# A change to a kernel

A Trainium2 kernel in raw Bass. Each change is traced through the code before it is run; then its result is given, and at the end why.

## The inputs

From the reference program:

~~~python
D_MODEL = 1024
BATCH = 1
SEQ = 1024
DEPTH = 1
DEC_BATCH = 8
DEC_SEQ = 4
PAST_LEN = 2048
PAGE_SIZE = 128
HEAD_DIM = 64
N_HEADS = 8
N_KV_HEADS = 2
GROUP = N_HEADS // N_KV_HEADS
ATTN_WIDTH = N_HEADS * HEAD_DIM
KV_WIDTH = N_KV_HEADS * HEAD_DIM
CMP_BLOCK = 64
CMP_HIDDEN = 128
SEL_BLOCK = CMP_BLOCK
N_SEL = 16
WINDOW = 512
WIN_QBLOCK = 128
SEL_QBLOCK = 64
ROT_DIM = HEAD_DIM // 4
ROPE_THETA = 500000.0
RNN_WIDTH = D_MODEL - ATTN_WIDTH
RNN_BLOCKS = 8
RNN_BLOCK_W = RNN_WIDTH // RNN_BLOCKS
CONV_W = 4
LRU_C = 8.0
D_FF = ((8 * D_MODEL + 3 * 256 - 1) // (3 * 256)) * 256
IN_COLS = 2 * RNN_WIDTH + ATTN_WIDTH + 6 * KV_WIDTH + 3 * N_HEADS
ATTN_SCALE = HEAD_DIM ** -0.5
EPS = 1e-6
NEG_INF = -1e30
FORCE_SCORE = 1e4
kernel_name = 'hymba_rglru_nsa_adaln_step'
~~~

The reference program's inputs, by name, type and shape:

~~~text
x_prompt: float32 [1, 1024, 1024]
x_sample: float32 [8, 4, 1024]
cache_cmp_kv: float32 [1, 160, 128, 2, 2, 64]
cache_sel_kv: float32 [1, 160, 128, 2, 2, 64]
state_win_kv: float32 [1, 8, 512, 2, 2, 64]
state_conv: float32 [1, 8, 3, 512]
state_lru_h: float32 [1, 8, 512]
page_table: int32 [8, 16]
c_prompt: float32 [1, 1024]
c_sample: float32 [8, 1024]
ln1_g: float32 [1, 1024]
ln2_g: float32 [1, 1024]
w_ada: float32 [1, 1024, 6144]
b_ada: float32 [1, 6144]
w_in: float32 [1, 1024, 2328]
conv_w: float32 [1, 4, 512]
conv_b: float32 [1, 512]
lru_wa: float32 [1, 8, 64, 64]
lru_ba: float32 [1, 512]
lru_wx: float32 [1, 8, 64, 64]
lru_bx: float32 [1, 512]
lru_lambda: float32 [1, 512]
cmp_pe: float32 [1, 2, 64, 64]
cmp_w1: float32 [1, 2, 64, 64, 128]
cmp_w2: float32 [1, 2, 128, 64]
gn_rnn: float32 [1, 512]
gn_attn: float32 [1, 512]
w_out: float32 [1, 1024, 1024]
w_gate: float32 [1, 1024, 2816]
w_up: float32 [1, 1024, 2816]
w_down: float32 [1, 2816, 1024]
final_g: float32 [1024]
~~~

## The kernel

This version passes the check below. Parts that the changes do not touch are left out, as marked.

~~~python
import math
from contextlib import ExitStack
import numpy as np
import concourse.bass as bass
from concourse import mybir
F32 = mybir.dt.float32
F32R = mybir.dt.float32r
I32 = mybir.dt.int32
ALU = mybir.AluOpType
ACT = mybir.ActivationFunctionType
AX = mybir.AxisListType.X
ds = bass.ds
P = 128
D_MODEL = 1024
SEQ = 1024
DEC_BATCH = 8
DEC_SEQ = 4
PAST_LEN = 2048
PAGE_SIZE = 128
N_PAGES = PAST_LEN // PAGE_SIZE
HEAD_DIM = 64
N_HEADS = 8
N_KV = 2
GROUP = N_HEADS // N_KV
ATTN_WIDTH = N_HEADS * HEAD_DIM
KV_WIDTH = N_KV * HEAD_DIM
# ... lines 27 to 47 left out
KR = RNN_WIDTH // P
# ... lines 49 to 51 left out
KV_COLS = 6 * KV_WIDTH
# ... lines 53 to 56 left out
NBS = PAST_LEN // BLOCK
SG = DEC_BATCH // 4
BT = DEC_BATCH // SG
QR = N_KV * DEC_SEQ * GROUP
TP = PAST_LEN // P
# ... lines 62 to 106 left out
    ct, st = np.ones((P, ROWS), f), np.zeros((P, ROWS), f)
# ... lines 108 to 143 left out
class Ctx:
# ... lines 145 to 147 left out
        self.ps = [self.psum[:, j * 512:(j + 1) * 512] for j in range(8)]
    def sems(self, names):
        made = [self.nc.alloc_semaphore(name=n) for n in names.split()]
        self.made += made
        return made
# ... lines 153 to 156 left out
def sb(nc, stack, name, shape, dt=F32):
    return stack.enter_context(nc.sbuf_tensor(name, shape, dt))
# ... lines 159 to 180 left out
def front(k, xT, x_nat, w, f_nat, mods, vec, state, cT, ident, ones, eps, page_rows, page_parts, space, w1, zt, hid, w2k, w2v, zero,
          bias, cv_st, stash_stored, ahead):
    nc, ps, d = k.nc, k.ps, k.dram
    (ident_loaded, vec_loaded, cond_loaded, state_loaded, x_loaded0, x_loaded1, x_loaded2, x_loaded3, x_loaded4, w_loaded0, w_loaded1,
# ... lines 185 to 188 left out
     out_taken) = k.sems(" ".join("s1_" + n for n in (
# ... lines 190 to 196 left out
    w_loaded, w1_loaded = [w_loaded0, w_loaded1], [w1_loaded0, w1_loaded1]
# ... lines 198 to 209 left out
    with ExitStack() as st:
# ... lines 211 to 225 left out
        def _(sp):
            sp.dma_start(ident[:, :], d["ident"]).then_inc(ident_loaded, 16)
            sp.dma_start(pe_nat[:, :].rearrange("p (c d) -> p c d", c=2), d["cmp_pe"][0].rearrange("c l d -> l c d")).then_inc(pe_loaded, 16)
            def load_factors(q):
                if q >= 2:
                    sp.wait_ge(mods_summed, q - 1)
                sp.dma_start(w[q % 2], w_view[:, :, q * WC * P:(q + 1) * WC * P]).then_inc(w_loaded[q % 2], 16)
# ... lines 233 to 251 left out
            sp.wait_ge(out_taken, 2 + SG - 1)
# ... lines 253 to 255 left out
        def _(pool):
# ... lines 257 to 268 left out
            for name, (a, b) in VEC.items():
                src = d[name]
                while len(src.shape) > 1:
                    src = src.rearrange("a b -> (a b)") if len(src.shape) == 2 else src.rearrange("a b c -> (a b c)")
                pool.dma_start(vec_nat[a:b, :], src.rearrange("(r n) -> r n", n=P)).then_inc(vec_loaded, 16)
# ... lines 274 to 292 left out
        def _(pe):
# ... lines 294 to 320 left out
            def sum_factors(q):
                pe.wait_ge(w_loaded[q % 2], 16 * (q // 2 + 1))
# ... lines 323 to 334 left out
            def turn(s):
# ... lines 336 to 340 left out
                src = rows[g][n % 2].rearrange("p (l c n) -> p l c n", c=2, n=KV_WIDTH)[:, 2 * l:2 * l + 2]
# ... lines 342 to 445 left out
        def _(dve):
# ... lines 447 to 511 left out
            dve.tensor_copy(hid[:, 0, 0, :], ps[4][:, 0:SG * P]).then_inc(out_taken, 1)
            for g in range(SG):
                dve.wait_ge(out_summed, g + 2)
                dve.tensor_copy(cv_st[:, g * BT:(g + 1) * BT, :], ps[g][0:NBS, :].rearrange("p (b n) -> p b n", b=BT)
                                ).then_inc(out_taken, 1)
            dve.wait_ge(out_taken, 1 + SG)
# ... lines 518 to 527 left out
class Slots:
    def __init__(self, k, tag, raw):
        self.raw = raw
        self.loaded = k.sems(f"{tag}_loaded0 {tag}_loaded1")
    def fill(self, sp, load):
        for n in range(2):
            for x in load(sp, n, self.raw[n]):
                x.then_inc(self.loaded[n], 16)
def project_and_recur(k, load, n_blocks, first, h_hi, h_f, h_lo, w_hi, w_lo, x_nat, streams, set1, wa, w_ada, f_nat, tables, vec, state, mods,
                      cT, ident, factors, shifts, g_of, tabs_loaded, last_stored, rot, rot_loaded, w_nat, w_loaded, stash_stored):
    nc, ps, d = k.nc, k.ps, k.dram
    KB, NGR = KD // 2, NG
    groups = [(g * GR, (g + 1) * GR) for g in range(NG)]
    (hi_done, lo_done, used, gain_ready, tail_turned, tail_scaled, rows_turned, rows_v, rows_a, x_hi_done, x_lo_done, x_lo_pool, taken0,
     taken1, stepped) = k.sems(" ".join("s2_" + n for n in (
         "hi_done lo_done used gain_ready tail_turned tail_scaled rows_turned rows_v rows_a x_hi_done x_lo_done x_lo_pool taken0 "
         "taken1 stepped").split()))
    (cleared, gates_w_loaded, conv_done, gated, gate_taken, abs_ready, exp_ready, decay_ready, decayed, base_ready, rooted, gelu_done,
     last_ready, last_turned, last_copied, ada_loaded0, ada_loaded1, ada_summed, ada_taken, last_taken) = k.sems(" ".join("s3_" + n for n in (
         "cleared gates_w_loaded conv_done gated gate_taken abs_ready exp_ready decay_ready decayed base_ready rooted gelu_done "
         "last_ready last_turned last_copied ada_loaded0 ada_loaded1 ada_summed ada_taken last_taken").split()))
    raw, loaded, taken, ada_loaded = first.raw, first.loaded, [taken0, taken1], [ada_loaded0, ada_loaded1]
# ... lines 550 to 562 left out
    z_in, z_gate, qT = streams[:, 0:KR], streams[:, KR:2 * KR], streams[:, 2 * KR:]
# ... lines 564 to 572 left out
    with ExitStack() as st:
# ... lines 574 to 580 left out
        def _(sp):
# ... lines 582 to 586 left out
            for n in range(2, n_blocks):
                sp.wait_ge(lo_done, n - 1)
                for x in load(sp, n, raw[n % 2]):
                    x.then_inc(loaded[n % 2], 16)
# ... lines 591 to 683 left out
        def _(act):
            def hi(n):
                act.wait_ge(loaded[n % 2], n // 2 * 32 + 32)
# ... lines 687 to 880 left out
def load_nat(sp, d, u, raw, loaded):
    c, h = u % KD, u // KD % 2
    at = NAT_COL + h * (NAT_COLS // 2)
    sp.dma_start(raw[u % 2], d["w_in"][0, c * P:(c + 1) * P, at:at + NAT_COLS // 2]).then_inc(loaded[u % 2], 16)
def keys_and_values(k, tabs_loaded, last_nat, last_stored, rot, rot_loaded, nat_raw, nat_hi, nat_lo, w_loaded, turned_rows, qtmp, z_sq, z_rstd, hT, h_hi, h_lo,
                    lo_rows, tail, qT, qR, z_gate, gn_rnn, kvn, kT, gates, k_new, v_new, gate_rows, ident, ones, eps,
                    kv_stored, scratch_stored, bias, ck_pair, cv_p):
    nc, ps, d = k.nc, k.ps, k.dram
    (rope_loaded, queries_rotated, rot_summed, turned_taken, hi_done, lo_done, used, nat_summed, nat_v, nat_a, stepped, keys_ready, gates_ready,
     staged_clear, z_summed, z_rooted, z_rated, z_acc, z_scaled, z_stepped, z_rows, w1_loaded0, w1_loaded1, w2_loaded, cleared, pair_clear,
     cmp_turned, cmp_v, cmp_a, cmp_summed, cmp_nat, cmp_gathered, hid_ready, out_summed, pair_set, cv_set, tail_set, tailed, tail_v,
     tail_a) = k.sems(" ".join("s4_" + n for n in (
# ... lines 893 to 902 left out
    with ExitStack() as st:
# ... lines 904 to 997 left out
        def _(pe):
# ... lines 999 to 1019 left out
            def tail_rows(u):
# ... lines 1021 to 1024 left out
                pe.wait_ge(w_loaded[u % 2], u // 2 * 16 + 16)
# ... lines 1026 to 1163 left out
        def _(act):
            def copy(o, x):
                return act.activation(o, x, ACT.Copy)
            def hi(u):
                act.wait_ge(w_loaded[u % 2], u // 2 * 16 + 16)
# ... lines 1169 to 1220 left out
        def _(dve):
            s = Steps(dve, stepped)
# ... lines 1223 to 1225 left out
            def rotate(step):
                c, g = step // NG, step % NG
                cols = slice(g * GR, (g + 1) * GR)
                s.done(dve.tensor_tensor(qR[:, c, cols], qT[:, c, cols], cos_t[:, cols], ALU.mult))
# ... lines 1230 to 1234 left out
                s.done(dve.tensor_tensor(qR[:, c, cols], qR[:, c, cols], qtmp[:, step % 2, :], ALU.add))
# ... lines 1236 to 1282 left out
            for kind in range(2):
                col = 2 * KV_WIDTH * (1 + kind)
                s.done(dve.tensor_copy(v_new[:, kind, :], kvn[0:RS, TILES, col + KV_WIDTH:col + 2 * KV_WIDTH]))
# ... lines 1286 to 1291 left out
            dve.tensor_copy(cv_p[:, :], ps[3][0:NBP, 0:KV_WIDTH]).then_inc(cv_set, 1)
            dve.wait_ge(cv_set, 1)
            s.fence()
def load_w1(sp, d, at, w1, w1_loaded):
    view = d["cmp_w1"][0].rearrange("c (l m) d f -> (m d) c l f", m=2)
    for c in range(2):
        sp.dma_start(w1[:, c, :, :], view[:, c, ds(at, L_CHUNK // 2), :]).then_inc(w1_loaded, 16)
def load_past(pool, d, space, page_rows, g, n, loaded):
# ... lines 1300 to 1305 stand in the diff
def load_window(sp, d, g, wkv, win_loaded):
    for b in range(BT):
# ... lines 1308 to 1314 stand in the diff
     cmp_turned, cmp_copied, queries_spread, squared, rows_summed, sums_taken, pool_stepped) = k.sems(" ".join("s6_" + n for n in (
         "masks_loaded masks_cast k_hi_done k_lo_done q_hi_done q_doubled q_lo_done gates_picked v_clear v_spread scored max_ready "
         "q_clear probs_ready scaled coef_ready turned0 turned1 copied0 copied1 out_summed taken stepped cmp_scored cmp_shifted cmp_exp cmp_probs "
         "cmp_turned cmp_copied queries_spread squared rows_summed sums_taken pool_stepped").split()))
    WT = WINDOW // P
    order = [(i, t, br, h) for i in range(KA) for t in range(TILES) for br in (1, 2) for h in range(N_KV)]
    N = len(order)
    PER = N // KA
# ... lines 1323 to 1325 left out
    upto = [sum(second[:u + 1]) for u in range(N)]
    HQ = SEQ // 2
    DONE = N + 4
# ... lines 1329 to 1333 left out
    with ExitStack() as st:
        diag_b, tail_b, ident_b = [sb(nc, st, n, [P, P], F32R) for n in ("diag_r", "tail_r", "ident_r")]
        at = 0
        def take_space(n):
            nonlocal at
            at += n
            return space[:, at - n:at]
# ... lines 1341 to 1347 left out
        pT = [kvn[:, 0:TILES, 2 * KV_WIDTH:2 * KV_WIDTH + P], flat_kT[:, SEQ:2 * SEQ].rearrange("p (j n) -> p j n", j=TILES)] + [
# ... lines 1349 to 1366 left out
        def _(sp):
            sp.dma_start(diag[:, :], d["mask_diag"]).then_inc(masks_loaded, 16)
            sp.dma_start(tail[:, :], d["mask_tail"]).then_inc(masks_loaded, 16)
            sp.dma_start(space[:, 0:TILES * NBP], d["mask_cmp"]).then_inc(masks_loaded, 16)
            sp.dma_start(ck_s[:, :], d["cmp_stash_k"]).then_inc(stash_loaded, 16)
            sp.dma_start(cv_s[:, :, :].rearrange("p b n -> p (b n)"), d["cmp_stash_v"]).then_inc(stash_loaded, 16)
# ... lines 1373 to 1379 left out
            for g in range(SG):
                for b in range(BT):
                    for h in range(N_KV):
                        r0, row = b * QR + h * DEC_SEQ * GROUP, (g * BT + b) * DEC_SEQ
                        sp.dma_start(gate_rows[r0:r0 + DEC_SEQ * GROUP, g, :],
                                     d["gate_scratch"][h, row:row + DEC_SEQ, :].rearrange("s (g x) -> (s g) x", x=3)
                                     ).then_inc(gates_loaded, 16)
            sp.dma_start(d["new_win_sample"][0].rearrange("b s c h d -> b s (c h d)")[:, 0:WINDOW - DEC_SEQ, :],
                         d["state_win_kv"][0].rearrange("b s c h d -> b s (c h d)")[:, DEC_SEQ:, :]).then_inc(win_copied, 16)
# ... lines 1389 to 1391 left out
            wkv, mask_win = window_views(win_space, score_space)
            load_window(sp, d, 0, wkv, win_loaded)
            sp.dma_start(mask_win, d["mask_win"]).then_inc(mask_win_loaded, 16)
            sp.wait_ge(kv_stored, 16 * (5 + DEC_BATCH))
        @block.gpsimd
        def _(pool):
# ... lines 1398 to 1402 left out
            for dst, src in ((ident_b, ident), (diag_b, diag), (tail_b, tail)):
                pool.tensor_copy(dst[:, :], src[:, :]).then_inc(masks_cast, 1)
            def spread():
# ... lines 1406 to 1408 left out
                for b in range(BT):
                    for h in range(N_KV):
                        part = slice(h * HEAD_DIM, (h + 1) * HEAD_DIM)
                        c0 = b * QR + h * DEC_SEQ * GROUP
                        for dst, src in ((q_plain, qT), (q_rot, qR)):
                            for g in range(SG):
                                row = SEQ + (g * BT + b) * DEC_SEQ
                                s.then(pool.tensor_copy(
                                    dst[part, g * BT + b, c0:c0 + DEC_SEQ * GROUP].rearrange("p (s g) -> p s g", g=GROUP),
                                    src[part, :, row:row + DEC_SEQ].rearrange("p g s -> p s g")))
                                yield
            s = Steps(pool, pool_stepped)
            def square(tile):
# ... lines 1422 to 1424 left out
                for n, c in enumerate((i // 2, 2 + i // 2)):
                    x = attnT[:, c, rows]
                    if i == 1 and n == 0:
                        s.then(pool.tensor_tensor(acc[:, rows], x, x, ALU.mult))
                        continue
# ... lines 1430 to 1437 left out
            for n in range(N + 12):
                if n < N:
                    w, j = len(tiles_of[n]) * P, slice(n % 4, n % 4 + 1)
                    i, t, br, h = order[n]
                    pool.wait_ge(coef_ready, n + 1)
                    pool.tensor_scalar(probs[n % 3][:, 0:w], probs[n % 3][:, 0:w], coef[:, j],
                                       gsel[i % 2][:, t, br, h:h + 1], ALU.mult, ALU.mult).then_inc(scaled, 1)
# ... lines 1445 to 1450 stand in the diff
                pass
            pool.wait_ge(scaled, N)
        @block.tensor
        def _(pe):
            def compress_scores(i):
# ... lines 1456 to 1459 left out
                for t in range(TILES):
                    m = pe.matmul(ps[5][:, t * N_KV * NBP:(t + 1) * N_KV * NBP], lhsT=qT[:, i, t * P:(t + 1) * P],
# ... lines 1462 to 1469 left out
            def qk(n):
# ... lines 1471 to 1484 left out
                for a, b in ([(0, max(w, 2 * P))] if w <= 512 else [(0, w // 2), (w // 2, w)]):
                    held = [(x, m) for x, m in masks.items() if a <= x < b]
                    keys = slice(k0 + a, k0 + b)
                    pe.matmul(psum[:, at + a:at + b], lhsT=QD[h][:, tile], rhs=KS[h][:, br - 1, keys],
                              start=True, stop=False, skip_group_check=True)
                    m = pe.matmul(psum[:, at + a:at + b], lhsT=QL[h][:, tile], rhs=KS[h][:, br - 1, keys],
                                  start=False, stop=not held, skip_group_check=True)
                    for x, mask in held:
                        m = pe.matmul(psum[:, at + x:at + x + P], lhsT=ident_b[:, :], rhs=mask[:, :],
                                      start=False, stop=(x, mask) == held[-1], skip_group_check=True)
                m.then_inc(scored, 1)
# ... lines 1496 to 1510 left out
            def weighted(v):
                i, t, br, _ = order[2 * v]
                bank = ps[6 + t % 2]
                if br == 1:
# ... lines 1515 to 1517 left out
                    pe.matmul(bank[:, 0:P], lhsT=vx[:, t % 4, :], rhs=cT[i % 2][:, t // 4, :], start=True, stop=False, skip_group_check=True)
# ... lines 1519 to 1522 left out
                for j, kt in enumerate(tiles):
                    for h in range(N_KV):
                        col = 2 * KV_WIDTH * br + KV_WIDTH + h * HEAD_DIM
                        m = pe.matmul(bank[own[h], 0:P], lhsT=kvn[:, kt, col:col + HEAD_DIM], rhs=pT[(2 * v + h) % 4][:, j, :],
                                      start=False, stop=(br == 2 and j == len(tiles) - 1), skip_group_check=True)
# ... lines 1528 to 1536 left out
            for n in range(2, DONE):
                i, u = trip_of(n)
                if n < N:
# ... lines 1540 to 1610 left out
        def _(dve):
            s = Steps(dve, stepped)
            def stage(i, half):
                cols = slice(half * HQ, (half + 1) * HQ)
                at = (i * 2 + half) * N_KV
                if i:
                    dve.wait_ge(scored, (i - 1) * PER + (half + 1) * PER // 2)
                for h in range(N_KV):
                    dve.tensor_scalar(QD[h][own[h], cols], qR[own[h], i, cols], SCALE, None, ALU.mult).then_inc(q_hi_done, 1)
# ... lines 1620 to 1649 left out
            def top(n):
                dve.wait_ge(scored, n + 1)
# ... lines 1652 to 1685 left out
            for n in range(1, DONE):
                i, u = trip_of(n)
                if n < N:
                    top(n)
                if n - 1 < N:
                    weigh(n - 1)
                if 0 <= n - 3 < N:
# ... lines 1693 to 1708 left out
            dve.tensor_copy(attn_sum[:, :], ps[4][:, 0:2 * TILES:2]).then_inc(sums_taken, 1)
            dve.wait_ge(sums_taken, 1)
def return_rows(sp, d, g, out, attn, out_stored, out_back):
    sp.dma_start(d["attn_scratch"][g].rearrange("b r n -> (b r) n"), out).then_inc(out_stored, 16)
    sp.wait_ge(out_stored, 16 * (g + 1))
    for b in range(BT):
        for h in range(N_KV):
            src = d["attn_scratch"][g, b, h * DEC_SEQ * GROUP:(h + 1) * DEC_SEQ * GROUP,
                                    h * HEAD_DIM:(h + 1) * HEAD_DIM].rearrange("(s q) n -> s q n", q=GROUP)
            row = (g * BT + b) * DEC_SEQ
# ... lines 1719 to 1733 stand in the diff
    TURNS = [("cmp", 0, 0, False), ("win", 0, 4, False), ("win", 4, 1, True)] + [
        ("sel", 4 * j, 4, False) for j in range(4)] + [("sel", 16, 1, True)]
    NT = len(TURNS)
    SLOTTED = [0, 1, 2, NT - 1]
    PARTS = NT - 1
    NU = len(SLOTTED)
# ... lines 1740 to 1746 stand in the diff
        kT_all = sb(nc, st, "kTs", [P, 4, 512])
        first_base = nc.sbuf_base - 4 * 512 * 4
        first_raw = nc.alloc_sbuf_tensor_at("ff_raw0", [P, 2 * KD, P], F32, offset=first_base)
        kTs = [kT_all[:, j, :] for j in range(4)]
        sel, win = score_space[:, 0:NS], score_space[:, NS:NS + NW]
        cmp_ = sb(nc, st, "cmp_scores", [P, NBS])
        cmp_g = sb(nc, st, "cmp_gated", [P, NBS])
        pT = [score_space[:, NS + NW + j * 4 * P:NS + NW + (j + 1) * 4 * P].rearrange("p (t n) -> p t n", t=4)
# ... lines 1755 to 1758 left out
        earlier = space[:, 0:square].rearrange("p (a b) -> p a b", a=NCAND)
        ranks = space[:, square:3 * square].rearrange("p (x a b) -> p x a b", x=2, a=NCAND)
        same = space[:, 3 * square:3 * square + P]
        out = space[:, 3 * square + P:3 * square + 2 * P]
# ... lines 1763 to 1776 left out
        def _(sp):
            sp.dma_start(mask_new[:, :, :].rearrange("p g n -> p (g n)"), d["mask_new"]).then_inc(masks_loaded, 16)
            sp.dma_start(same, d["same_query"]).then_inc(masks_loaded, 16)
            sp.dma_start(space[:, 0:square], d["earlier"]).then_inc(earlier_loaded, 16)
            for g in range(SG):
                if g + 1 < SG:
                    sp.wait_ge(p_used, NU * g + 3)
                    load_window(sp, d, g + 1, wkv, win_loaded)
                else:
                    sp.wait_ge(k_used, SG * UN)
                    for x in load_out(d, 0, first_raw):
                        sp.dma_start(*x).then_inc(first_loaded, 16)
                sp.wait_ge(out_taken, g + 1)
                if g + 1 < SG:
                    return_rows(sp, d, g, out, attn, out_stored, out_back)
        @block.gpsimd
        def _(pool):
            pool.memset(zero[:, :], 0.0).then_inc(consts_set, 1)
            for g in range(SG):
# ... lines 1796 to 1806 stand in the diff
        def _(pe):
            pe.wait_ge(consts_set, 1)
            pe.wait_ge(stash_loaded, 32)
            pe.wait_ge(mask_win_loaded, 16)
            for g in range(SG):
# ... lines 1812 to 1822 left out
                def turn_k(w):
                    c, b = unit(w)
                    n = g * UN + w
                    if n >= 2:
                        copied(pe, k_copied_v, k_copied_a, n - 2, 0)
                    if w == 0:
                        pe.wait_ge(win_loaded, 16 * BT * (g + 1))
                    if c in (1, 3):
                        pe.wait_ge(kv_loaded[c // 2 * BT + b], 16 * (g + 1))
                    src = wkv if c == 0 else kv
                    for j in range(4):
                        m = pe.transpose(ps[2 + n % 2][:, j * P:(j + 1) * P], src[:, b, (max(c - 1, 0) * 4 + j), 0:KV_WIDTH],
                                         ident[:, :])
                    m.then_inc(k_turned, 1)
                def score(w):
                    c, b = unit(w)
                    n = g * UN + w
                    copied(pe, k_copied_v, k_copied_a, n, 0)
                    if b == 0:
                        if g or c == CH - 1:
# ... lines 1843 to 1848 left out
                    pe.matmul(ps[BANK[c]][rows, :], lhsT=q_rot[:, g * BT + b, rows], rhs=kTs[n % 4], start=True, stop=True,
                              skip_group_check=True).then_inc(k_used, 1)
# ... lines 1851 to 1864 left out
                def pv(j):
# ... lines 1866 to 1868 left out
                    for i in range(max(count, 1)):
                        for b in range(BT):
                            col = slice(b * QR, (b + 1) * QR)
                            if br == "cmp":
                                lhs, rhs = pT[n % 2][0:NBS, 0, col], cv_s[:, g * BT + b, :]
                            elif new:
                                lhs, rhs = pT[n % 2][0:RS, 0, col], v_new[:, 0 if br == "sel" else 1, :]
                            else:
                                lhs, rhs = pT[n % 2][:, i, col], wkv[:, b, tile + i, KV_WIDTH:2 * KV_WIDTH]
                            m = pe.matmul(ps[6][col, 0:P], lhsT=lhs, rhs=rhs, start=False, stop=False,
                                          skip_group_check=True)
                    m.then_inc(p_used, 1)
                def pv_past(half):
                    for i in range(half * HT, (half + 1) * HT):
                        for b in range(BT):
                            rows = slice(b * QR, (b + 1) * QR)
                            m = pe.matmul(ps[6][rows, 0:P], lhsT=sel[:, i * P + b * QR:i * P + (b + 1) * QR],
                                          rhs=kv[:, b, i, KV_WIDTH:2 * KV_WIDTH], start=False, stop=False, skip_group_check=True)
                            if i == (half + 1) * HT - 1:
                                m.then_inc(kv_used, 1)
                def units(a, b, at_once):
                    for w in range(a, a + at_once):
                        turn_k(w)
                    for w in range(a, b, at_once):
                        if w + at_once < b:
                            for x in range(at_once):
# ... lines 1895 to 1897 left out
                if g:
                    pe.wait_ge(out_taken, g)
                pe.matmul(ps[6][:, 0:P], lhsT=zero[:, :], rhs=mask_win[:, 0:P], start=True, stop=False, skip_group_check=True
                          ).then_inc(opened, 1)
                misc(0, over_samples(lambda b: ck_s[:, (g * BT + b) * NBS:(g * BT + b + 1) * NBS], q_plain, NBS))
# ... lines 1903 to 1927 left out
                pe.matmul(ps[6][:, 0:P], lhsT=zero[:, :], rhs=mask_win[:, 0:P], start=False, stop=True, skip_group_check=True
# ... lines 1929 to 1948 left out
        def _(act):
            def copy(o, x):
                return act.activation(o, x, ACT.Copy)
            s = Steps(act, act_stepped)
            for g in range(SG):
# ... lines 1954 to 1967 left out
                if g == 0:
                    act.activation(attn_sum[:, :], attn_sum[:, :], ACT.Sqrt, bias=eps[:, 0:1], scale=1.0 / ATTN_WIDTH).then_inc(attn_rooted, 1)
        @block.vector
        def _(dve):
            s = Steps(dve, stepped)
            dve.wait_ge(mask_win_loaded, 16)
            dve.wait_ge(masks_loaded, 32)
            dve.wait_ge(gates_loaded, 16 * DEC_BATCH * N_KV)
            for g in range(SG):
# ... lines 1977 to 1983 left out
                def weight(j, gate, rows, dst):
                    s.then(dve.reciprocal(stat[:, j, 2:3], stat[:, j, 1:2]))
                    if j == 0:
                        dve.tensor_scalar(cmp_[:, :], cmp_[:, :], stat[:, j, 2:3], None, ALU.mult).then_inc(cmp_norm, 1)
                        dve.wait_ge(cmp_norm, g + 1)
                        dve.tensor_scalar(dst, rows, gate_rows[:, g, gate:gate + 1], None, ALU.mult).then_inc(probs_scaled, 1)
# ... lines 1990 to 2064 left out
                if g == SG - 1:
                    dve.wait_ge(attn_rooted, 1)
# ... lines 2067 to 2072 left out
                if g:
                    dve.wait_ge(out_stored, 16 * g)
                dve.tensor_copy(out, ps[6][:, 0:P]).then_inc(out_taken, 1)
# ... lines 2076 to 2097 left out
def trunk(k, attnT, rate_rows, s_base, h_base, first_base, first_raw, loaded0, sample_out, out_stored, out_back, streams_flat, h_flat, attn, z_gate, xT, mods, vec, ident, ones, eps,
          win_copied):
    nc, ps, d = k.nc, k.ps, k.dram
    (loaded1, hi_done, lo_done, used, out_half, gate_summed, silu_done, mixed, hid_hi_done, hid_lo_done) = k.sems(
        " ".join("s9_" + n for n in ("loaded1 hi_done lo_done used out_half gate_summed silu_done mixed hid_hi_done "
                                     "hid_lo_done").split()))
    (attn_squared, attn_rooted, gain_loaded, attn_scaled, rates_spread, rows_scaled, z_hi_done, z_lo_done, attn_turned, m_hi_done, m_lo_done, x_mid, x_out,
     mid_acc, n3_summed, n3_rooted, n3_rated, h_scaled, h_ready, h_hi_done, h_lo_done, pad_clear, out_acc,
     last_squared, last_acc, x_gained, n4_summed, n4_rooted, n4_rated, y_turned, y_taken_a, y_taken_v, y_stored0, y_stored1, tail_stored,
     stepped, act_stepped, pool_stepped) = k.sems(" ".join("s10_" + n for n in (
# ... lines 2108 to 2111 left out
    loaded, y_stored = [loaded0, loaded1], [y_stored0, y_stored1]
# ... lines 2113 to 2124 left out
    with ExitStack() as st:
# ... lines 2126 to 2140 left out
        def placed(name, base, at, n):
            return nc.alloc_sbuf_tensor_at(name, [P, n, GR], F32R, offset=base + 4 * at)
# ... lines 2143 to 2162 left out
        def _(sp):
            for n in range(1, LEAD):
                if n >= 2:
                    sp.wait_ge(lo_done, n + 1)
                for x in load_out(d, n, raw[n % 2]):
                    sp.dma_start(*x).then_inc(loaded[n % 2], 16)
# ... lines 2169 to 2171 left out
            for g in range(NG):
                b0 = LEAD + g * FF_BLOCKS
                with sp.Fori(0, UP // 2) as i:
                    for p in range(2):
                        sp.wait_ge(lo_done, i * 2 + b0 + p + 1)
                        for j in range(2):
                            sp.dma_start(raw[p][:, j * KD:(j + 1) * KD, :], up_views[j][:, :, ds(i * (2 * P) + p * P, P)]
                                         ).then_inc(loaded[p], 16)
                b0 += UP
                with sp.Fori(0, KD // 2) as i:
                    for n in range(2 * HALVES):
                        sp.wait_ge(lo_done, i * (2 * HALVES) + b0 + n + 1)
                        k0, at = n % HALVES * HB, i * (2 * P) + n // HALVES * P
                        for a, b in ((0, HB // 2), (HB // 2, HB)):
                            sp.dma_start(raw[n % 2][:, a:b, :], down_view[:, k0 + a:k0 + b, ds(at, P)]
                                         ).then_inc(loaded[n % 2], 16)
# ... lines 2188 to 2196 left out
            sp.wait_ge(win_copied, 16)
# ... lines 2198 to 2324 left out
        def _(act):
            s = Steps(act, act_stepped)
            def hi(i, per, b, n):
                q = b % 2
                act.wait_ge(loaded[q], i * (per // 2 * 32) + b // 2 * 32 + 32)
                act.wait_ge(used, i * per + b + 1)
                split_hi(act, w_hi[q][:, 0:n, :], raw[q][:, 0:n, :]).then_inc(hi_done, 1)
            def part(p):
# ... lines 2333 to 2339 left out
                dst, src = part_views(p, m_hi)
                split_hi(act, dst, src).then_inc(m_hi_done, 1)
# ... lines 2342 to 2395 left out
            act.wait_ge(out_back, 16 * DEC_BATCH * N_KV)
            act.activation(h_f[0:RS, 0:2, 0:ATTN_WIDTH // 2], attn[0:RS, TILES, :].rearrange("p (a n) -> p a n", a=2), ACT.Square, accum_out=rows_rstd[0:RS, :]).then_inc(attn_squared, 1)
            act.wait_ge(attn_squared, 1)
            act.activation(rows_rstd[0:RS, :], rows_rstd[0:RS, :], ACT.Sqrt, bias=eps[0:RS, 0:1], scale=1.0 / ATTN_WIDTH
                           ).then_inc(attn_rooted, 1)
# ... lines 2401 to 2452 left out
        def _(dve):
# ... lines 2454 to 2458 left out
            def part(p):
                dve.wait_ge(m_hi_done, p + 1)
                dst, src = part_views(p, m_lo)
                split_lo(dve, dst, src, part_views(p, m_hi)[0]).then_inc(m_lo_done, 1)
# ... lines 2463 to 2556 left out
            dve.wait_ge(attn_rooted, 1)
# ... lines 2558 to 2619 left out
        def _(pool):
# ... lines 2621 to 2658 left out
            pool.wait_ge(out_back, 16 * DEC_BATCH * N_KV)
# ... lines 2660 to 2695 left out
def hymba_step(nc, dram):
    with ExitStack() as outer:
        k = Ctx(nc, outer, dram)
        ident = sb(nc, outer, "ident_m", [P, P])
        ones = sb(nc, outer, "ones_m", [P, P])
        eps = sb(nc, outer, "eps", [P, 1])
        vec = sb(nc, outer, "vec", [P, N_VEC])
        mods = sb(nc, outer, "mods", [P, 6 * KD, COND])
# ... lines 2704 to 2712 stand in the diff
        dram["cmp_stash_k"] = nc.dram_tensor("cmp_stash_k", (P, SG * P), F32, kind="Internal").ap()
        dram["cmp_stash_v"] = nc.dram_tensor("cmp_stash_v", (NBS, DEC_BATCH * KV_WIDTH), F32, kind="Internal").ap()
        V = {n: vec[:, a:b] for n, (a, b) in VEC.items()}
        def factor(j):
# ... lines 2717 to 2723 left out
        z_in, z_gate, qT = streams[:, 0:KR], streams[:, KR:2 * KR], streams[:, 2 * KR:]
        qR, merged = z_in, streams[:, KR:]
# ... lines 2726 to 2730 left out
        v_new = sb(nc, samp, "v_new", [RS, 2, KV_WIDTH])
        cT = nc.alloc_sbuf_tensor_at("cT", [P, KD, 32], F32, offset=nc.sbuf_base - 2 * KV_WIDTH * 4)
        gate_rows = sb(nc, samp, "gate_rows", [P, SG, 3])
        page_rows = sb(nc, samp, "page_rows", [P, SG, N_LCH], I32)
        page_parts = sb(nc, samp, "page_parts", [P, 2, DEC_BATCH], I32)
# ... lines 2736 to 2741 left out
        rate_rows = qR.rearrange("p k r -> p (k r)")[:, rate_at:rate_at + SEQ].rearrange("p (t n) -> p t n", t=TILES)
# ... lines 2743 to 2751 left out
        def placed(name, shape, offset, dt=F32):
            return nc.alloc_sbuf_tensor_at(name, shape, dt, offset=offset)
        compressed = ExitStack()
        attn_sum = sb(nc, compressed, "attn_sum", [P, TILES])
        ck_s = sb(nc, compressed, "ck_s", [P, DEC_BATCH * NBS])
        cv_s = sb(nc, compressed, "cv_s", [NBS, DEC_BATCH, KV_WIDTH])
        cv_base = nc.sbuf_base - DEC_BATCH * KV_WIDTH * 4
        wa = placed("wa", [P, 2, KR, P], cv_base)
        z_tmp = placed("z_tmp", [P, 2, GR], cv_base)
        qtmp = placed("q_tmp", [P, 2, GR], q_base)
        turned_rows = placed("cmp_turned_rows", [P, BLOCK // 2, 2, N_KV * NBP], q_base)
        ck_pair = sb(nc, compressed, "ck_pair", [P, N_KV, NBP])
        cv_p = sb(nc, compressed, "cv_p", [NBP, KV_WIDTH])
        cmp_bias = sb(nc, compressed, "cmp_bias", [P, 2])
        with ExitStack() as inp:
            kvn = sb(nc, inp, "kvn", [P, TILES + 1, KV_COLS])
            kv_base = nc.sbuf_base - (TILES + 1) * KV_COLS * 4
# ... lines 2769 to 2771 left out
            with ExitStack() as proj:
# ... lines 2773 to 2775 left out
                raw = [sb(nc, proj, "s2_raw0", [P, KB, P]), placed("s2_raw1", [P, KB, P], kv_base + raw1_at)]
                first = Slots(k, "s2", [r[:, :, :] for r in raw])
                k.made = []
                with ExitStack() as early:
                    w1 = [placed(f"w1_{p}", [P, 2, L_CHUNK // 2, CMP_HIDDEN], q_base + p * 2 * L_CHUNK // 2 * CMP_HIDDEN * 4) for p in range(2)]
                    w_early = [placed("early_ada0", [P, KD, WC * P], kv_base)[:, :, :],
                               sb(nc, early, "early_ada1", [P, KD, WC * P])[:, :, :]]
                    front_at = kv_base + KD * WC * P * 4
                    zero = placed("zero", [P, 512], front_at, mybir.dt.bfloat16)
                    w2k = placed("w2k", [P, N_KV, P], front_at + 1024)
                    w2v = placed("w2v", [P, HEAD_DIM], front_at + 2048)
                    early_nat = placed("early_nat", [P, WC * P], front_at + 2304)
                    assert front_at + 2304 + WC * P * 4 <= kv_base + raw1_at
                    hid = placed("hid", [P, 2, SG, 2 * P], kt_base)
                    wide = 2 * P + 2
                    zts = placed("zt", [P, 2, 2, wide], kt_base + 4 * SG * 2 * 2 * P)
                    zt = [zts[:, p, :, :] for p in range(2)]
                    cv_st = placed("cv_staged", [NBS, DEC_BATCH, KV_WIDTH], kt_base + 4 * SG * 2 * 2 * P)
                    front(k, xT, x_nat, w_early, early_nat[:, :], mods, vec, state, cT, ident, ones, eps, page_rows, page_parts,
# ... lines 2795 to 2799 left out
                h_f = placed("h_rows_f32", [P, KD, ROWS], lo_base)
                lo_rows = placed("lo_rows", [P, KD, ROWS], lo_base)
                nat_at = kv_base + 4 * KV_COLS * 4
                nat_low = kv_base + 6 * KV_COLS * 4
                nat_raw = [placed(f"nat_raw{q}", [P, NAT_COLS // 2], nat_at + q * NAT_SLOT)[:, :] for q in range(2)]
                nat_hi = [placed(f"nat_hi{q}", [P, NAT_COLS // 2], nat_low + 2 * q * NAT_SLOT, F32R)[:, :] for q in range(2)]
                nat_lo = [placed(f"nat_lo{q}", [P, NAT_COLS // 2], nat_low + (2 * q + 1) * NAT_SLOT, F32R)[:, :] for q in range(2)]
                tail_f = placed("tail_rows", [P, KD, RS], cv_base + 2 * GR * 4)
                h_hi = placed("h_hi", [P, KD, ROWS], h_base, F32R)
                w_hi = [placed(f"s2_hi{q}", [P, KB, P], q_base + q * slot, F32R) for q in range(2)]
                w_lo = [placed(f"s2_lo{q}", [P, KB, P], q_base + (2 + q) * slot, F32R) for q in range(2)]
                w_ada = [placed(f"late_ada{m}", [P, KD, LATE_WC * P], kv_base + m * late)[:, :, :] for m in range(2)]
                set1_t = placed("lru_set1", [P, 2, ROWS], kv_base + set1_at)
                last_nat = project_and_recur(k, load, 4 * (KR + KA // 2), first, h_hi, h_f, h_lo, w_hi, w_lo, x_nat, streams,
                                  [set1_t[:, 0, :], set1_t[:, 1, :]], wa, w_ada, ck_s, [kT[:, 0, :], kT[:, 1, :]], vec, state, mods,
                                  cT, ident, factor(1), lambda c: factor(0)[:, c, :], V["ln1_g"], tabs_loaded, last_stored,
                                  ck_s[:, 0:P], rot_loaded, nat_raw, w_loaded, stash_stored)
            keys_and_values(k, tabs_loaded, last_nat, last_stored, ck_s[:, 0:P], rot_loaded, nat_raw, nat_hi, nat_lo, w_loaded, turned_rows, qtmp, z_tmp[:, 0, :],
                            z_tmp[:, 1, :], hT, h_hi, h_lo, lo_rows, tail_f[:, :, :], qT, qR, z_gate, V["gn_rnn"], kvn, kT, gates, k_new, v_new, gate_rows, ident, ones,
                            eps, kv_stored, scratch_stored, cmp_bias, ck_pair, cv_p)
            prompt_attention(k, q_plain, q_rot, qT, qR, kvn, kT, gates, ck_pair, cv_p, attnT, attn_sum, ident, ones, kv_stored, scratch_stored,
# ... lines 2821 to 2833 stand in the diff
              attn, z_gate, xT, mods, vec, ident, ones, eps, win_copied)
        mixers.close()
_INS = ['x_prompt', 'x_sample', 'cache_cmp_kv', 'cache_sel_kv', 'state_win_kv', 'state_conv', 'state_lru_h',
        'page_table', 'c_prompt', 'c_sample', 'ln1_g', 'ln2_g', 'w_ada', 'b_ada', 'w_in', 'conv_w', 'conv_b',
        'lru_wa', 'lru_ba', 'lru_wx', 'lru_bx', 'lru_lambda', 'cmp_pe', 'cmp_w1', 'cmp_w2', 'gn_rnn', 'gn_attn',
# ... lines 2839 to 2860 left out
~~~

## The check

Each version is built for the chip and then run in the instruction-level simulator with its race detector on. The run must end, and the outputs must be finite and agree with the reference within bounds. A version can fail by a data race, a semaphore race, a deadlock, NaN or inf, wrong values, a read of memory that it has not written, or a refusal by the build. The simulator fills memory that was never written with NaN and refuses most reads of bytes that still belong to an earlier tile.

## Change 1, to the kernel above

~~~diff
--- before.py
+++ after.py
@@ -1300,6 +1300,11 @@
     cmp_rows = d["cache_cmp_kv"][0].rearrange("a (r l) c h d -> (a r) (l c h d)", l=L_CHUNK)
     pool.indirect_dma_start(past_rows(space, g, n % 2), None, cmp_rows,
                             bass.IndirectOffsetOnAxis(ap=page_rows[:, g, n:n + 1], axis=0)).then_inc(loaded[g][n % 2], 16)
+def gather_past(pool, d, kv_of, page_parts, half, n, loaded):
+    ht = TP // 2
+    runs = d["cache_sel_kv"][0].rearrange("a (r t) c h d -> (a r) (t c h d)", t=ht)
+    pool.indirect_dma_start(kv_of[:, half * ht:(half + 1) * ht, :].rearrange("p t n -> p (t n)"), None, runs,
+                            bass.IndirectOffsetOnAxis(ap=page_parts[:, half, n:n + 1], axis=0)).then_inc(loaded, 16)
 def window_views(win_space, score_space):
     at = PAST_LEN + RS + WINDOW + RS + 2 * 4 * P
     return (win_space[:, 0:BT * WP * 2 * KV_WIDTH].rearrange("p (b t n) -> p b t n", b=BT, t=WP), score_space[:, at:at + WP * P])
@@ -1308,7 +1313,7 @@
         sp.dma_start(wkv[:, b, :, :], d["state_win_kv"][0, g * BT + b].rearrange("(p t) c h d -> p t (c h d)", p=P)
                      ).then_inc(win_loaded, 16)
 def prompt_attention(k, q_plain, q_rot, qT, qR, kvn, kT, gates, ck_pair, cv_p, attnT, attn_sum, ident, ones, kv_stored, scratch_stored,
-                     gate_rows, gates_loaded, space, win_space, score_space, win_loaded, mask_win_loaded, win_copied, ck_s, cv_s, stash_loaded):
+                     gate_rows, gates_loaded, space, win_space, score_space, win_loaded, mask_win_loaded, win_copied, ck_s, cv_s, stash_loaded, past_last, page_parts, past_ahead):
     nc, ps, psum, d = k.nc, k.ps, k.psum, k.dram
     (masks_loaded, masks_cast, k_hi_done, k_lo_done, q_hi_done, q_doubled, q_lo_done, gates_picked, v_clear, v_spread, scored, max_ready,
      q_clear, probs_ready, scaled, coef_ready, turned0, turned1, copied0, copied1, out_summed, taken, stepped, cmp_scored, cmp_shifted, cmp_exp, cmp_probs,
@@ -1445,6 +1450,10 @@
                     pool.wait_ge(scaled, n + 1)
                 if n >= 10 and n % 4 == 2 and (n - 10) // 4 // TILES in (1, KA - 1):
                     square((n - 10) // 4)
+                if n == N - 1:
+                    pool.wait_ge(scored, N)
+                    for half in range(2):
+                        gather_past(pool, d, past_last, page_parts, half, BT - 1, past_ahead[half])
                 if n < PER:
                     next(steps, None)
             for _ in steps:
@@ -1719,15 +1728,16 @@
             sp.dma_start(attn[row:row + DEC_SEQ, TILES, h * GROUP * HEAD_DIM:(h + 1) * GROUP * HEAD_DIM].rearrange(
                 "s (q n) -> s q n", q=GROUP), src).then_inc(out_back, 16)
 def sample_attention(k, q_plain, q_rot, k_new, v_new, gate_rows, ck_s, cv_s, page_parts, attn, ident, eps, space, win_space,
-                     score_space, gates_loaded, out_stored, out_back, first_loaded, win_loaded, mask_win_loaded, stash_loaded, attn_sum, rate_rows):
+                     score_space, gates_loaded, out_stored, out_back, first_loaded, win_loaded, mask_win_loaded, stash_loaded, attn_sum, rate_rows, past_ahead):
     nc, ps, d = k.nc, k.ps, k.dram
     (masks_loaded, earlier_loaded, consts_set, misc_summed, misc_taken, k_turned, k_copied_v, k_copied_a, k_used,
      chunk_taken, exp_ready, exp_done, cmp_norm, probs_scaled, p_turned, p_copied_v, p_copied_a, p_used, kv_used, opened, out_done,
      out_taken, attn_rooted, stepped, act_stepped, *kv_loaded) = k.sems(" ".join("s7_" + n for n in (
          "masks_loaded earlier_loaded consts_set misc_summed misc_taken k_turned k_copied_v k_copied_a k_used "
          "chunk_taken exp_ready exp_done cmp_norm probs_scaled p_turned p_copied_v p_copied_a p_used kv_used opened out_done "
-         "out_taken attn_rooted stepped act_stepped kv_loaded00 kv_loaded01 kv_loaded02 kv_loaded03 "
-         "kv_loaded10 kv_loaded11 kv_loaded12 kv_loaded13").split()))
+         "out_taken attn_rooted stepped act_stepped kv_loaded00 kv_loaded01 kv_loaded02 "
+         "kv_loaded10 kv_loaded11 kv_loaded12").split()))
+    kv_loaded = kv_loaded[0:BT - 1] + past_ahead[0:1] + kv_loaded[BT - 1:] + past_ahead[1:2]
     NS, NW = PAST_LEN + RS, WINDOW + RS
     CH = 5
     UN = CH * BT
@@ -1740,7 +1750,6 @@
     BANK = [0, 1, 4, 5, 0]
     MISC = 4
     HT = TP // 2
-    runs = d["cache_sel_kv"][0].rearrange("a (r t) c h d -> (a r) (t c h d)", t=HT)
     with ExitStack() as st:
         kv = sb(nc, st, "past_kv", [P, BT, TP, 2 * KV_WIDTH])
         wkv, mask_win = window_views(win_space, score_space)
@@ -1796,11 +1805,11 @@
                 for half in range(2):
                     for b in range(BT):
                         n = g * BT + b
+                        if g == 0 and b == BT - 1:
+                            continue
                         if g:
                             pool.wait_ge(kv_used, (2 * (g - 1) + half) * BT + b + 1)
-                        pool.indirect_dma_start(kv[:, b, half * HT:(half + 1) * HT, :].rearrange("p t n -> p (t n)"), None, runs,
-                                                bass.IndirectOffsetOnAxis(ap=page_parts[:, half, n:n + 1], axis=0)
-                                                ).then_inc(kv_loaded[half * BT + b], 16)
+                        gather_past(pool, d, kv[:, b, :, :], page_parts, half, n, kv_loaded[half * BT + b])
             for sem in kv_loaded:
                 pool.wait_ge(sem, 16 * SG)
         @block.tensor
@@ -2704,9 +2713,9 @@
         state = sb(nc, outer, "state", [P, KR, 4 * DEC_BATCH])
         xT = sb(nc, outer, "xT", [P, KD, ROWS])
         (kv_stored, scratch_stored, gates_loaded, win_copied, tabs_loaded, last_stored, win_loaded, mask_win_loaded, rot_loaded, stash_stored,
-         stash_loaded, *w_loaded) = k.sems(
+         stash_loaded, past_ahead0, past_ahead1, *w_loaded) = k.sems(
             "kv_stored scratch_stored gates_loaded win_copied tabs_loaded last_stored win_loaded mask_win_loaded rot_loaded stash_stored "
-            "stash_loaded w_nat_loaded0 w_nat_loaded1")
+            "stash_loaded past_ahead0 past_ahead1 w_nat_loaded0 w_nat_loaded1")
         k.made = []
         dram["gate_scratch"] = nc.dram_tensor("gate_scratch", (N_KV, RS, 3 * GROUP), F32, kind="Internal").ap()
         dram["attn_scratch"] = nc.dram_tensor("attn_scratch", (SG, BT, QR, KV_WIDTH), F32, kind="Internal").ap()
@@ -2821,13 +2830,15 @@
                              gate_rows, gates_loaded,
                              hT[:, :, :].rearrange("p k r -> p (k r)")[:, (TILES + 1) * ATTN_WIDTH:],
                              qR.rearrange("p k r -> p (k r)"), qT.rearrange("p k r -> p (k r)"), win_loaded, mask_win_loaded, win_copied,
-                             ck_s, cv_s, stash_loaded)
+                             ck_s, cv_s, stash_loaded, placed("past_last", [P, TP, 2 * KV_WIDTH], kv_base + (BT - 1) * TP * 2 * KV_WIDTH * 4),
+                             page_parts, [past_ahead0, past_ahead1])
         k.recycle()
         out_stored, out_back, first_loaded = k.sems("out_stored out_back first_loaded")
         first_base, first_raw, sample_out = sample_attention(
                          k, q_plain, q_rot, k_new, v_new, gate_rows, ck_s, cv_s, page_parts, attn, ident, eps,
                          hT[:, :, :].rearrange("p k r -> p (k r)")[:, (TILES + 1) * ATTN_WIDTH:],
-                         qR.rearrange("p k r -> p (k r)"), qT.rearrange("p k r -> p (k r)"), gates_loaded, out_stored, out_back, first_loaded, win_loaded, mask_win_loaded, stash_loaded, attn_sum, rate_rows)
+                         qR.rearrange("p k r -> p (k r)"), qT.rearrange("p k r -> p (k r)"), gates_loaded, out_stored, out_back, first_loaded, win_loaded, mask_win_loaded, stash_loaded, attn_sum, rate_rows,
+                         [past_ahead0, past_ahead1])
         compressed.close()
         samp.close()
         trunk(k, attnT, rate_rows, s_base, h_base, first_base, first_raw, first_loaded, sample_out, out_stored, out_back, streams[:, :, :].rearrange("p k r -> p (k r)"), hT[:, :, :].rearrange("p k r -> p (k r)"),
~~~

### Trace

1. The hunks in order.
 - `gather_past` is a new helper: one indirect load of half of each of a sample's pages, runs of 8 token rows.
 - `prompt_attention` gains `past_last, page_parts, past_ahead`.
 - Its pool loop, at `n == N - 1`, waits `scored >= N` and issues two gathers for sample `BT - 1`.
 - `sample_attention` gains `past_ahead`, drops the names `kv_loaded03` and `kv_loaded13`, and rebuilds the `kv_loaded` list. The local `runs` goes.
 - Its pool loop skips `g == 0, b == BT - 1` and otherwise calls the helper.
 - `hymba_step` makes `past_ahead0` and `past_ahead1`, places `past_last` and passes it on.

2. Constants: SG = 2, BT = 4, TP = 16, KV_WIDTH = 128, QR = 32, KA = 4 by ATTN_WIDTH / P, TILES = 8 by SEQ / P. `order` then has 4·8·2·2 = 128 entries, so N = 128, PER = 32 and the trigger is n = 127.

3. Helper shapes. `ht` is 8, the same as the old HT. The destination for half 0 is `[:, 0:8, :]`, flattened to 2048 floats; half 1 is `[:, 8:16, :]`. The source row is `(t c h d)` with t = 8, also 8·256 = 2048 floats. `kv[:, b, :, :]` is three-dimensional, as is `past_last`, so both callers fit. The index column is `page_parts[:, half, n:n+1]` of a [P, 2, 8] tile. The early call passes n = BT - 1 = 3, which is g·BT + b for g = 0, b = 3. The early call fetches the intended sample.

4. Does `past_last` cover the bytes later read as `kv[:, 3]`? One sample takes 16·256·4 = 16384 bytes per partition. The placement is `kv_base + 3·16384 = kv_base + 49152`, ending at kv_base + 65536. `kv_base` is the address of `kvn`, computed just after `kvn` is taken as the first tile of `inp`. `inp` has closed when `sample_attention` runs, and `kv` is the first tile its stack takes. The tiles of `compressed` still open below both are the same. `kv` therefore starts at `kv_base`, and its sample 3 is at +49152. The addresses coincide, and dtype F32 and layout [TP, 256] match. The read has another name, but the bytes were physically written by the gathers; `placed` aliases such as `nat_raw` over `kvn` show that names may share bytes.

5. Who owns +49152 to +65536 during the prompt phase? `kvn` takes 9·768·4 = 27648 bytes, so it ends before the range, and its tail slots used as `pT[0]` are inside it. `kT` follows at a base left out; `pT[1]` uses `flat_kT[:, SEQ:2*SEQ]`, which ends 8192 bytes into `kT`. If `kT` starts directly behind `kvn`, that is about +35840, still below. The tiles after these are in left-out lines 1341 to 1366. Operands QD, QL and KS are each sizable: one 1024-column plane is 4096 bytes and a two-branch KS is 8192. The gate on `scored` fits a range made of these operands. Whether `probs` or another `pT` shares it is not printed, so this stays an open risk.

6. Does `pool.wait_ge(scored, N)` cover the QK readers? In `qk(n)` the last matmul carries `m.then_inc(scored, 1)`, one increment for each n. All matmuls of n = 127, the masks through `ident_b` included, precede that increment. The Trainium skill's TensorE page says matmuls start and complete in program order, and the PSUM page says an engine-attached update fires on completion. The value 128 therefore means every QK read of QD, QL, KS and the masks has ended. Writers of those operands are ordered before the PE reads through the `q_*`, `k_*` and `masks_cast` waits. For QK operands the overwrite is closed.

7. What still runs afterwards? Pool is at n = 127, with 12 more loop trips for `square`, which touches `attnT` and `acc`. PE still has transposes of `probs`, weighted products from `kvn`, `pT`, `vx` and `cT`, and row sums. DVE and ScalarE still copy into `pT` and `attnT`. Of these, `kvn`, `pT[0]` and `pT[1]` lie below +49152 by step 5. `vx`, `cT`, `probs` and the other two `pT` are given in left-out lines; the printed text decides nothing against them.

8. Can the new wait hang? At n = 127 pool has already met `pool.wait_ge(coef_ready, 128)`. DVE's `top(127)` waits `scored >= 128` before `weigh(127)` can follow. The wait is thus satisfied by a condition already reached. At n = 0 or a middle n = 64 the new branch is not entered. No cycle arises.

9. Are the index and descriptors ready? `page_parts` is passed to `front` and belongs to `samp`, which is open throughout. The old gathers read it with no further wait in `sample_attention`, after the front had finished. The prompt phase also begins after the front block. DMA sources are inputs in DRAM, and the gathers are issued by GpSimd, which the skill's DMA page gives for indirect DMA.

10. List order. After the star unpack `kv_loaded` has six entries: 00, 01, 02, 10, 11, 12. The rebuild gives [00, 01, 02, ahead0, 10, 11, 12, ahead1]. `turn_k` waits `kv_loaded[c // 2 * BT + b]`: c = 1, b = 3 gives index 3, ahead0; c = 3, b = 3 gives index 7, ahead1. c = 2 reads tiles 4 to 7, still half 0. The indices agree with the halves.

11. Counts. For g = 0, ahead0 has 16 from the prompt call and PE waits 16·1. For g = 1, pool waits `kv_used >= (0 + 0)·4 + 4 = 4` before half 0 and 8 before half 1, then adds 16, and PE waits 32. The final pool loop waits 16·SG = 32 on all eight. Each semaphore has one DMA in flight: the second starts only after PE used the data of the first. Sixteen cannot be met by mixed increments.

12. Do the two semaphores survive `k.recycle()`? They are created in the `k.sems` call that precedes `k.made = []`, like `win_loaded` and `stash_loaded`, which also cross from the prompt to the sample phase. They are not in the list that is recycled, so they keep their counts. The live total in the sample phase is unchanged; in earlier phases it grows by two.

13. Does anything of the sample phase write kv sample 3 early? `kTs`, `cmp_scores` and the rest are allocated after `kv`; `wkv` and `sel` live in `win_space` and `score_space`. For g = 0 the skip leaves only the early gather as a writer. The two halves write +49152..57344 and +57344..65536, disjoint.

14. Weighing: semaphore counts, indices, aliasing with `kv` and the wait all close. The riskiest new access is the gather into +49152..65536 while the prompt tail runs; `pool.wait_ge(scored, N)` closes it for QK operands, and only the unseen placement of late-read tiles could reopen it, as a data race. The forecast is a pass.

Verdict before the run: it passes the check (chance of passing: 76 in 100).

### Result

The version read memory that it had not written, or went out of bounds.

~~~text
RuntimeError: Attempt to read data for sbuf tensor past_kv (id: 108) accessed memory that's potentially conflicting with
  - past_last_5113 (line 2762, 
~~~

## Trying a fix

The message is cut after `past_last_5113 (line 2762,`. It refuses a read through `past_kv` because its bytes belong to `past_last`; 108 is the id of `past_kv`. The early gathers write `kv_base + 3*16384` to `kv_base + 65536` as `past_last`, but at g = 0 `turn_k` and `pv_past` read them as `kv[:, 3]`. The change set this off by placing a second tensor and skipping the `kv` gather for that sample. Step 4 took equal addresses as enough; `nat_raw` over `kvn` does not show a write under one name read under another. A repair needs one tensor for all gathers and reads. Placing the whole `past_kv` before the prompt phase does that, with no special case for sample 3. The sample stack must still reserve its bytes, so that `kTs` follows them.

~~~diff
--- before.py
+++ after.py
@@ -1729,5 +1729,5 @@
                 "s (q n) -> s q n", q=GROUP), src).then_inc(out_back, 16)
 def sample_attention(k, q_plain, q_rot, k_new, v_new, gate_rows, ck_s, cv_s, page_parts, attn, ident, eps, space, win_space,
-                     score_space, gates_loaded, out_stored, out_back, first_loaded, win_loaded, mask_win_loaded, stash_loaded, attn_sum, rate_rows, past_ahead):
+                     score_space, gates_loaded, out_stored, out_back, first_loaded, win_loaded, mask_win_loaded, stash_loaded, attn_sum, rate_rows, past_ahead, kv):
     nc, ps, d = k.nc, k.ps, k.dram
     (masks_loaded, earlier_loaded, consts_set, misc_summed, misc_taken, k_turned, k_copied_v, k_copied_a, k_used,
@@ -1752,5 +1752,5 @@
     HT = TP // 2
     with ExitStack() as st:
-        kv = sb(nc, st, "past_kv", [P, BT, TP, 2 * KV_WIDTH])
+        sb(nc, st, "past_space", [P, BT, TP, 2 * KV_WIDTH])
         wkv, mask_win = window_views(win_space, score_space)
         kT_all = sb(nc, st, "kTs", [P, 4, 512])
@@ -2827,9 +2827,10 @@
                             z_tmp[:, 1, :], hT, h_hi, h_lo, lo_rows, tail_f[:, :, :], qT, qR, z_gate, V["gn_rnn"], kvn, kT, gates, k_new, v_new, gate_rows, ident, ones,
                             eps, kv_stored, scratch_stored, cmp_bias, ck_pair, cv_p)
+            past_kv = placed("past_kv", [P, BT, TP, 2 * KV_WIDTH], kv_base)
             prompt_attention(k, q_plain, q_rot, qT, qR, kvn, kT, gates, ck_pair, cv_p, attnT, attn_sum, ident, ones, kv_stored, scratch_stored,
                              gate_rows, gates_loaded,
                              hT[:, :, :].rearrange("p k r -> p (k r)")[:, (TILES + 1) * ATTN_WIDTH:],
                              qR.rearrange("p k r -> p (k r)"), qT.rearrange("p k r -> p (k r)"), win_loaded, mask_win_loaded, win_copied,
-                             ck_s, cv_s, stash_loaded, placed("past_last", [P, TP, 2 * KV_WIDTH], kv_base + (BT - 1) * TP * 2 * KV_WIDTH * 4),
+                             ck_s, cv_s, stash_loaded, past_kv[:, BT - 1, :, :],
                              page_parts, [past_ahead0, past_ahead1])
         k.recycle()
@@ -2839,5 +2840,5 @@
                          hT[:, :, :].rearrange("p k r -> p (k r)")[:, (TILES + 1) * ATTN_WIDTH:],
                          qR.rearrange("p k r -> p (k r)"), qT.rearrange("p k r -> p (k r)"), gates_loaded, out_stored, out_back, first_loaded, win_loaded, mask_win_loaded, stash_loaded, attn_sum, rate_rows,
-                         [past_ahead0, past_ahead1])
+                         [past_ahead0, past_ahead1], past_kv)
         compressed.close()
         samp.close()
~~~

Every gather and read of the past pages now goes through the one placed tensor, so sample 3 is read under the name that wrote it. `past_space` keeps the 65536 bytes reserved and is never accessed. Semaphore counts and addresses do not change. The remaining risks are a late prompt tile in the left-out lines under +49152 to +65536, and a race in the sample phase that the refusal hid. It does not show in the printed lines, so a pass is likely. Chance of passing: 83 in 100.

The patched version passed the check.

The pass confirms that matching names remove the refusal. The waits, bytes and traffic stay as they were, so the patch only quiets the check; it was not run on a chip. It keeps the early gathers and gives up no overlap. "A repair needs one tensor for all gathers and reads" is too strong: it is enough that a write and the reads of what it wrote share a tensor, so sample 3 could keep its own tensor for g = 0 if the reads at g = 0 used it.

## Why change 1 failed

The deciding rule is in the check: most reads are refused when their bytes still belong to another tile, whatever values they hold. Before the change, `sample_attention` issued the g = 0 gathers of all four samples into `kv` itself, so the tensor that was written was the tensor that was read.

By the printed allocations both names cover the same bytes in the same layout, and the full count of 16 orders the read. The skill's DMA page says the data has landed by then. Only the checker objects. Not run on a chip.

The trace in hindsight. Step 4 went wrong. It found that the addresses coincide, then closed with "The read has another name, but the bytes were physically written by the gathers". The check asks which tile owns the bytes, not only whether they were written.

The printed code showed the fault: the `continue` leaves the prompt call as the only writer of sample 3 for g = 0, and `pv_past` reads that sample under the other name with `rhs=kv[:, b, i, KV_WIDTH:2 * KV_WIDTH]`. Step 13 stated that the early gather is the sole writer and did not ask under which name. Step 14 repeated the closure as "aliasing with `kv`".

Step 5 also misplaces `pT[0]`: `kvn[:, 0:TILES, ...]` is columns 256 to 383 of the first 8 slots, not tail slots. Its conclusion that this lies below +49152 stands. The race left open in steps 5 and 7 would apply equally to the patched version, which issues the same gathers into the same bytes behind the same wait and passed.

To carry over. When a load is moved ahead of its buffer's allocation by placing a second tensor at the same address, check that each read uses the name under which its bytes were last written. Equal addresses and a correct semaphore wait do not satisfy a checker that tracks ownership by tile.
